# A change to a kernel

A Trainium2 kernel in raw Bass. Each change is traced through the code before it is run; then its result is given, and at the end why.

## The inputs

From the reference program:

~~~python
D_MODEL = 1024
BATCH = 1
SEQ = 1024
DEPTH = 1
N_MIXERS = 2
N_HGRN = (DEPTH + N_MIXERS - 1) // N_MIXERS
N_CONV = DEPTH // N_MIXERS
HGRN_EXPAND = 128
HGRN_HEADS = D_MODEL // HGRN_EXPAND
HGRN_DK = HGRN_EXPAND
HGRN_FDIM = HGRN_HEADS * HGRN_DK
HGRN_DV = D_MODEL // HGRN_HEADS
HGRN_CHUNK = 64
CONV_WIDTH = 31
FFN_CONV_WIDTH = 3
D_FF = 2816
N_MOD = 6
EPS = 1e-6
kernel_name = "hybrid_hgrn2_conformer_convffn_adaln"
_drawn_inputs = setup_inputs
def setup_inputs(seed: int = 0) -> dict:
    key = jax.random.key(seed)
    ks = jax.random.split(key, 24)
    D, F = D_MODEL, D_FF
    nrm = lambda k, shape, s: jax.random.normal(k, shape, jnp.float32) * s
    return {
        "x": nrm(ks[0], (BATCH, SEQ, D), 1.0),
        "c": nrm(ks[1], (BATCH, D), 1.0),
        "ada_w": nrm(ks[2], (DEPTH, D, N_MOD * D), 0.5 * D ** -0.5),
        "ada_b": nrm(ks[3], (DEPTH, N_MOD * D), 0.02),
        "pre_mix_g": 1.0 + nrm(ks[4], (DEPTH, D), 0.02),
        "post_mix_g": 1.0 + nrm(ks[5], (DEPTH, D), 0.02),
        "pre_ffn_g": 1.0 + nrm(ks[6], (DEPTH, D), 0.02),
        "post_ffn_g": 1.0 + nrm(ks[7], (DEPTH, D), 0.02),
        "hgrn_w_in": nrm(ks[8], (N_HGRN, D, 2 * HGRN_FDIM + 2 * D), D ** -0.5),
        "hgrn_lb_logits": nrm(ks[9], (DEPTH + 1, HGRN_FDIM), 1.0),
        "hgrn_gnorm_g": 1.0 + nrm(ks[10], (N_HGRN, HGRN_DV), 0.02),
        "hgrn_w_out": nrm(ks[11], (N_HGRN, D, D), D ** -0.5),
        "conv_w_in": nrm(ks[12], (N_CONV, D, 2 * D), D ** -0.5),
        "conv_b_in": nrm(ks[13], (N_CONV, 2 * D), 0.02),
        "conv_dw_w": nrm(ks[14], (N_CONV, CONV_WIDTH, D), CONV_WIDTH ** -0.5),
        "conv_dw_b": nrm(ks[15], (N_CONV, D), 0.02),
        "conv_ln_g": 1.0 + nrm(ks[16], (N_CONV, D), 0.02),
        "conv_ln_b": nrm(ks[17], (N_CONV, D), 0.02),
        "conv_w_out": nrm(ks[18], (N_CONV, D, D), D ** -0.5),
        "conv_b_out": nrm(ks[19], (N_CONV, D), 0.02),
        "ffn_w_up": nrm(ks[20], (DEPTH, D, 2 * F), D ** -0.5),
        "ffn_dw_w": nrm(ks[21], (DEPTH, FFN_CONV_WIDTH, 2 * F), FFN_CONV_WIDTH ** -0.5),
        "ffn_dw_b": nrm(ks[22], (DEPTH, 2 * F), 0.02),
        "ffn_w_down": nrm(ks[23], (DEPTH, F, D), F ** -0.5),
    }
def setup_inputs(seed=0):
    import zlib
    import numpy as np
    out = dict(_drawn_inputs(seed))
    spreads = {}
    factors = {'pre_mix_g': 7.453,
     'post_mix_g': 8.0,
     'pre_ffn_g': 20.739,
     'post_ffn_g': 34.09,
     'hgrn_gnorm_g': 8.0,
     'ffn_dw_b': 21.505}
    for name, (base, spread) in spreads.items():
        noise = np.random.default_rng([zlib.crc32(name.encode()), seed]).standard_normal(out[name].shape)
        drawn = base * np.exp(spread * noise) if base else spread * noise
        out[name] = __import__('jax').numpy.asarray(drawn.astype(out[name].dtype))
    for name, factor in factors.items():
        out[name] = (out[name] * factor).astype(out[name].dtype)
    return out
~~~

## The kernel

This version passes the check below. Parts that the changes do not touch are left out, as marked.

~~~python
from contextlib import ExitStack
import concourse.bass as bass
from concourse import mybir
ALU = mybir.AluOpType
ACT = mybir.ActivationFunctionType
F32 = mybir.dt.float32
F32R = mybir.dt.float32r
I32 = mybir.dt.int32
AX_X = mybir.AxisListType.X
P = 128
EPS = 1e-6
BANK = 512
class Tally:
    def __init__(self):
        self.base, self.n = 0, 0
    def up(self):
        self.n += 1
        return 1
    @property
    def now(self):
        return self.base + self.n
    def restart(self, base):
        self.base, self.n = base, 0
def hybrid_layer(nc, x, c, ada_w, ada_b, pre_mix_g, post_mix_g, pre_ffn_g, post_ffn_g,
                 w_in, lb_logits, gnorm_g, w_out, w_up, dw_w, dw_b, w_down, out):
    T, D = x.shape[1], x.shape[2]
    NT = T // P
    KD = D // P
    H = KD
    F = w_down.shape[1]
    FT = F // P
    TH = T // BANK
    LEVELS = 7
    MASKED = 5
    AC = BANK
    JH = KD // 2
    START_PIECES = 2 * D // AC
    PIECES = 6 * D // AC - START_PIECES
    CP = AC // P
# ... lines 40 to 47 left out
    Q_COL, F_COL, I_COL, G_COL = 0, D, 2 * D, 3 * D
    x1_rows = nc.dram_tensor("x_after_mixer", (NT, P, D), F32, kind="Internal").ap()
    ctx = ExitStack()
    with ctx:
        def sb(name, shape, dt=F32, where=None):
            return (where or ctx).enter_context(nc.sbuf_tensor(name, shape, dt))
        def sem(name):
            return ctx.enter_context(nc.semaphore(name))
        ident = sb("ident", [P, P])
        ones = sb("ones", [P, P])
        level_mask = sb("level_mask", [P, MASKED, P // 2])
        minus_half = sb("minus_half", [P, 8])
        VR = 7 * KD + 1
# ... lines 61 to 101 left out
        START_PE = 2
        START_COLS = [v * D + r * AC for r in range(2) for v in range(2)]
        start_acc = [ada_acc[:, :], states[:, 0:AC // P, :].rearrange("p n d -> p (n d)")]
        start_row = mod_flat[0:1, 0:AC]
        x_sb = oT
        vec_rows = tok[0:VR, 0, :]
        dw_rows = states[0:2 * FT, 0:4, :]
        h_f32 = [q_dec[:, 0:BANK], q_dec[:, BANK:T],
                 tok[:, 0:NT // 2, :].rearrange("p n d -> p (n d)"), tok[:, NT // 2:NT, :].rearrange("p n d -> p (n d)")]
        head.close()
        project = ExitStack()
        slabs = sb("slabs", [P, 3, D], F32, project)
        WO_EARLY = 5
# ... lines 115 to 118 left out
        def wo_split(k, part):
            return wo_early[:, k, part, :] if k < WO_EARLY else wo_late[:, k - WO_EARLY, part, :]
# ... lines 121 to 125 left out
        raw.close()
        wd_split0 = sb("wd_split0", [P, 2, BANK], F32R, up)
        wd_raw01 = sb("wd_raw01", [P, 2, BANK], F32, up)
        up_split = sb("up_split", [P, 2, 2, KD, P], F32R, up)
        act = sb("act", [P, FT, T], F32, up)
# ... lines 131 to 135 left out
        a_split1 = sb("a_split1", [P, 2, T], F32R, down)
        wd_split1 = sb("wd_split1", [P, 2, BANK], F32R, down)
        a_split2 = sb("a_split2", [P, 2, T], F32R, down)
        wd_split2 = sb("wd_split2", [P, 2, BANK], F32R, down)
        wd_raw23 = sb("wd_raw23", [P, 2, BANK], F32, down)
        y_gained = sb("y_gained", [P, NT, D], F32, down)
        down.close()
# ... lines 143 to 146 left out
        POOL_TILES = (1, 4)
        squares = act[:, NT:NT + NT // 2, :].rearrange("p n (two d) -> p (n two) d", two=2)
        ps = ctx.enter_context(nc.psum_tensor("ps", [P, 8, BANK], F32))
        def pair(n):
            return ps[:, 2 * n:2 * n + 2, :].rearrange("p a b -> p (a b)")
        UNITS = [(r * (KD // 2) + n, half) for r in range(2) for half in range(2) for n in range(KD // 2)]
        UNIT_BANK = [4, 5, 6, 2, 3] + [4 + u % 3 for u in range(NT + KD - 5)]
        UNIT_BEFORE = [max([v for v in range(u) if UNIT_BANK[v] == UNIT_BANK[u]], default=None)
                       for u in range(NT + KD)]
        TAKES = LEVELS + 2
        def masks(n):
            return 2 * n if n <= 2 else n + 2
# ... lines 159 to 181 left out
        c_sig = sem("c_sig")
        x_squared = sem("x_squared")
        x_mean = sem("x_mean")
        x_normed = sem("x_normed")
# ... lines 186 to 259 left out
        def _(sp):
# ... lines 261 to 270 left out
            def load_w(n, col):
                sp.dma_start(w_raw[:, n % 2, :, :], w_in_cols[:, :, col]).then_inc(w_in_arrived[n % 2], 16)
            def load_piece(p):
                for s in range(2):
                    if not isinstance(p, int) or p > 0:
                        sp.wait_ge(ada_used, 2 * p - 1 + s)
                    sp.dma_start(ada_raw[:, s, :, :], ada_cols[:, s * JH:(s + 1) * JH,
                                                               bass.ts(p + START_PIECES, AC)]).then_inc(ada_in[s], 16)
                    if s == 1:
                        if not isinstance(p, int) or p > 0:
                            sp.wait_ge(ada_summed, p)
                        sp.dma_start(ada_bias[:, :], ada_b[:, bass.ts(p + START_PIECES, AC)]).then_inc(ada_in[1], 16)
            for i in range(NT):
                sp.dma_start(x_sb[:, i, :], x_rows[i]).then_inc(x_in[i], 16)
            for m in range(2 * START_PIECES):
                before = m - len(ada_slot)
# ... lines 287 to 341 left out
            for kk in range(4):
                if kk == 0:
                    sp.wait_ge(up_lo[1], FT)
                if kk == 2:
                    sp.wait_ge(upped[1], FT)
                sp.dma_start(wd_raw[kk], w_down_rows[kk, :, 0:BANK]).then_inc(wd_in[kk], 16)
            with sp.Fori(1, FT // 4) as m:
                for s in range(4):
                    sp.wait_ge(wd_lo, 4 * m + s - 3)
                    sp.dma_start(wd_raw[s], w_down_rows[4 * m + s, :, 0:BANK]).then_inc(wd_in[s], 16)
            for s in range(2):
                sp.wait_ge(wd_lo, FT + s - 5)
                sp.dma_start(wd_raw[s], w_down_rows[FT - 2 + s, :, 0:BANK]).then_inc(wd_in[s], 16)
            for s in range(2):
                sp.wait_ge(wd_lo, FT + s - 3)
                sp.dma_start(wd_raw[2 + s], w_down_rows[s, :, BANK:D]).then_inc(wd_in[2 + s], 16)
            def load_right(m, s):
                sp.wait_ge(wd_lo, FT + 4 * m + s - 1)
                sp.dma_start(wd_raw[s], w_down_rows[4 * m + s + 2, :, BANK:D]).then_inc(wd_in[s], 16)
            with sp.Fori(0, FT // 4 - 2) as m:
                for s in range(4):
# ... lines 363 to 379 left out
        def _(pool):
            own = Tally()
            pool.memset(ident[:, :], 0.0).then_inc(pool_own, own.up())
            pool.memset(level_mask[:, :, :], 1.0).then_inc(pool_own, own.up())
            pool.memset(ones[:, :], 1.0).then_inc(consts_made, 1)
            pool.memset(minus_half[:, :], -0.5).then_inc(consts_made, 1)
            pool.wait_ge(pool_own, own.now)
# ... lines 387 to 426 left out
        def _(sa):
            for i in range(NT):
                sa.wait_ge(x_in[i], 16)
                if i > 0:
                    sa.wait_ge(x_squared, i)
                sa.activation(pair(0), x_sb[:, i, :], ACT.Square,
                              accum_out=tiny[:, 5, i:i + 1]).then_inc(x_squared, 1)
                if i == 1:
                    sa.wait_ge(lb_shifted, 1)
                    sa.activation(stat[:, 5:7, :], stat[:, 5:7, :], ACT.Exp).then_inc(lb_exp, 1)
                    sa.activation(cond[:, :], vec_cols[:, 0:KD], ACT.Sigmoid).then_inc(c_sig, 1)
            def split_w(n, s, load):
                sa.wait_ge(w_in_arrived[s], 16 * load)
                if not isinstance(n, int) or n >= 2:
                    sa.wait_ge(projected, n - 1)
                sa.activation(w_split[:, s, 0, :, :], w_raw[:, s, :, :], ACT.Copy).then_inc(w_hi, 1)
            def ada_row(p, dst):
                sa.wait_ge(ada_spread, p + 1)
                sa.activation(mod_flat[:, bass.ts(dst, AC)], ps[:, 6, :], ACT.Copy).then_inc(ada_rowed, 1)
            def copy_start(p):
                sa.wait_ge(start_rowed, p + 1)
                sa.activation(start_row, ps[0:1, 7, :], ACT.Copy).then_inc(start_copied, 1)
            copy_start(0)
            split_w(0, 0, 1)
            copy_start(1)
            for u, (k, half) in enumerate(UNITS):
# ... lines 453 to 455 left out
                if u >= 4:
                    sa.wait_ge(h_split, u - 3)
                for dst in (h_f32[u % 4], hT[:, 0, k, 0:BANK])[:2 - half]:
                    last = sa.activation(dst, ps[:, UNIT_BANK[u], :], ACT.Identity, bias=mix_shift[:, k:k + 1],
                                         scale=mix_scale[:, k:k + 1])
                last.then_inc(h_scaled, 1)
# ... lines 462 to 466 left out
            def sigmoid_f(h):
                sa.wait_ge(projected, 4 * h + 1)
                if not isinstance(h, int) or h > 0:
                    sa.wait_ge(sig_used, 3 * h)
                sa.activation(gate[:, :], pair(0), ACT.Sigmoid).then_inc(sig_done, 1)
            def head_front(h):
                sa.wait_ge(projected, 4 * h + 2)
                sa.wait_ge(sig_used, 3 * h + 1)
                sa.activation(gate[:, :], pair(1), ACT.Sigmoid).then_inc(sig_done, 1)
                split_w(4 * h + 3, 1, 2 * h + 2)
                sa.wait_ge(projected, 4 * h + 3)
                sa.wait_ge(sig_used, 3 * h + 2)
                sa.activation(gate[:, :], pair(0), ACT.Copy).then_inc(values_copied, 1)
            def head_values(h):
                sa.wait_ge(values_turned, h + 1)
                sa.activation(v_tok[:, :, :].rearrange("p n d -> p (n d)"), pair(3), ACT.Copy).then_inc(v_ready, 1)
            def sigmoid_g(h):
                sa.wait_ge(projected, 4 * h + 4)
                sa.activation(gate[:, :], pair(1), ACT.Sigmoid).then_inc(sig_done, 1)
            def head_keys(h):
                sa.wait_ge(keys_turned, h + 1)
                sa.activation(tok[:, :, :].rearrange("p n d -> p (n d)"), pair(3), ACT.Copy).then_inc(keys_ready, 1)
            def head_square(h):
                sa.wait_ge(o_ready, h + 1)
                sa.activation(tok[:, :, :].rearrange("p n d -> p (n d)"), pair(3), ACT.Square).then_inc(o_squared, 1)
# ... lines 492 to 504 left out
            def split_wo(k):
                sa.wait_ge(wo_in[k % 2], 16 * (k // 2 + 1))
                sa.activation(wo_split(k, 0), slabs[:, 1 + k % 2, :], ACT.Copy).then_inc(wo_hi, 1)
            def split_o(i, q):
                if not isinstance(i, int) or i > 0:
                    sa.wait_ge(o_used[q], i)
                sa.activation(o_split[:, q, 0, :, :],
                              oT[:, q * (KD // 2):(q + 1) * (KD // 2), bass.ts(i, P)],
                              ACT.Copy).then_inc(o_hi[q], 1)
# ... lines 514 to 527 left out
            def square_y(i, u):
                sa.wait_ge(o_used[1], i + 1)
                sa.activation(pair(3), pair(u), ACT.Square, accum_out=tiny[:, 6, 0:1]).then_inc(y_squared, 1)
            def scale_h2(i, ks=range(KD)):
                sa.wait_ge(x1_turned, i + 1)
                for k in ks:
                    done = sa.activation(norm_tile[:, k * P:(k + 1) * P], pair(2)[:, k * P:(k + 1) * P],
                                         ACT.Identity, bias=ffn_shift[:, k:k + 1], scale=ffn_scale[:, k:k + 1])
                done.then_inc(h2_scaled, 1)
            def norm_x1(i, u):
                sa.wait_ge(x1_made, i + 1)
                sa.activation(pair(3), mod_rows[:, 1 + u, :], ACT.Square,
                              accum_out=tiny[:, 7, 0:1]).then_inc(x1_squared, 1)
                if not isinstance(i, int) or i > 0:
                    sa.wait_ge(h2_split, i)
                sa.wait_ge(rooted, 2 + H + 2 * i + 2)
                sa.activation(norm_tile, mod_rows[:, 1 + u, :], ACT.Copy,
                              scale=stat[:, 3, 0:1]).then_inc(x1_normed, 1)
# ... lines 546 to 556 left out
            def mixer_tile(i, u):
                split_o(i + 1, 0)
                square_y(i, u)
                split_o(i + 1, 1)
                scale_h2(i - 1)
                norm_x1(i, u)
# ... lines 563 to 567 left out
            def split_up(j, s):
                sa.wait_ge(up_in[s], 16 * (j + 1))
                if not isinstance(j, int) or j > 0:
                    sa.wait_ge(upped[s], j)
                sa.activation(up_split[:, s, 0, :, :], up_raw[:, s, :, :], ACT.Copy).then_inc(up_hi[s], 1)
# ... lines 573 to 580 left out
            def first_tap(j, s, dst):
                ft = j + s * FT
                sa.wait_ge(upped[s], j + 1)
                if not isinstance(j, int) or j > 0:
                    sa.wait_ge(gated, j)
                sa.activation(dst, pair(s), ACT.Identity, bias=dw_cols[:, 3, bass.ds(ft, 1)],
                              scale=dw_cols[:, 2, bass.ds(ft, 1)]).then_inc(tap0[s], 1)
            def sigmoid_a(j):
                sa.wait_ge(conved[0], j + 1)
                sa.activation(sig_a, conv_a, ACT.Sigmoid).then_inc(a_sig, 1)
# ... lines 591 to 605 left out
            def split_down(kk, k, r, load, freed=lambda kk: kk - 1, s=None):
                s = r % 2 if s is None else s
                if freed:
                    sa.wait_ge(downed, freed(kk))
                sa.activation(a_split[s][:, 0, :], act[:, k, :], ACT.Copy).then_inc(a_hi, 1)
                sa.wait_ge(wd_in[r], 16 * load)
                sa.activation(wd_split[s][:, 0, :], wd_raw[r], ACT.Copy).then_inc(wd_hi, 1)
            def square_out(half, t):
                sa.wait_ge(y_bank, half * NT + t + 1)
                sa.activation(y_gained[:, t, 0:BANK] if half == 0 else squares[:, t, :], ps[:, t, :], ACT.Square,
                              accum_out=tiny[:, half, t:t + 1]).then_inc(out_squared, 1)
            sa.wait_ge(up_lo[1], FT)
# ... lines 618 to 647 left out
        def _(ve):
            own = Tally()
            def link(ins):
                ins.then_inc(dve_own, own.up())
                ve.wait_ge(dve_own, own.now)
            ve.wait_ge(vecs_turned, 1)
            ve.tensor_copy(vec_cols[:, :], ps[:, 4, 0:VR]).then_inc(vecs_copied, 1)
            ve.wait_ge(vecs_copied, 1)
            l0, l1 = vec_cols[:, 3 * KD:4 * KD], vec_cols[:, 4 * KD:5 * KD]
# ... lines 657 to 660 left out
            ve.wait_ge(dw_turned, 1)
            ve.tensor_copy(dw_cols[:, :, :].rearrange("p t n -> p (t n)"), ps[:, 5, 0:8 * FT]).then_inc(vecs_copied, 1)
            ve.wait_ge(lb_exp, 1)
            link(ve.tensor_tensor(stat[:, 7, :], e0, e1, ALU.add))
# ... lines 665 to 670 left out
            for r in range(2):
                some = slice(r * (NT // 2), (r + 1) * (NT // 2))
                ve.wait_ge(x_squared, (r + 1) * (NT // 2))
                ve.tensor_scalar(tiny[:, 0, some], tiny[:, 5, some], 1.0 / D, EPS,
                                 ALU.mult, ALU.add).then_inc(x_mean, 1)
                ve.wait_ge(rooted, r + 1)
                for i in range(r * (NT // 2), (r + 1) * (NT // 2)):
                    ve.tensor_scalar(x_sb[:, i, :], x_sb[:, i, :], stat[:, 0, i:i + 1], None,
                                     ALU.mult).then_inc(x_normed, 1)
            def split_w(n, s):
                ve.wait_ge(w_hi, n + 1)
                ve.tensor_tensor(w_split[:, s, 1, :, :], w_raw[:, s, :, :], w_split[:, s, 0, :, :].bitcast(F32),
                                 ALU.subtract).then_inc(w_lo, 1)
# ... lines 684 to 702 left out
            def start_piece(p):
                acc = start_acc[p % 2]
                ve.wait_ge(start_in[2 * p], 16)
                if p >= 2:
                    ve.wait_ge(start_rowed, p - 1)
                for j in range(KD - START_PE):
                    m = 2 * p + j // JH
                    if j == JH:
                        ve.wait_ge(start_in[m], 16)
                    src = ada_slot[m % len(ada_slot)][:, j % JH, :]
                    if j == 0:
                        ins = ve.tensor_scalar(acc, src, cond[:, j:j + 1], None, ALU.mult)
                    else:
                        ins = ve.scalar_tensor_tensor(out=acc, in0=src, scalar=cond[:, j:j + 1],
                                                      in1=acc, op0=ALU.mult, op1=ALU.add)
                    if j < KD - START_PE - 1:
                        link(ins)
                ins.then_inc(start_summed, 1)
            def start_mod(p):
                some = slice(p // 2 * CP, (p // 2 + 1) * CP)
                first = 5 * KD + p % 2 * KD + p // 2 * CP
                bias = vec_cols[:, first:first + CP]
                ve.wait_ge(start_turned, p + 1)
                if p % 2 == 0:
                    ve.tensor_tensor(mix_shift[:, some], ps[:, 7, 0:CP], bias, ALU.add).then_inc(mix_made, 1)
                else:
                    link(ve.scalar_tensor_tensor(out=mix_scale[:, some], in0=ps[:, 7, 0:CP], scalar=1.0, in1=bias,
                                                 op0=ALU.add, op1=ALU.add))
                    ve.tensor_tensor(mix_scale[:, some], mix_scale[:, some],
                                     vec_cols[:, KD:2 * KD][:, some], ALU.mult).then_inc(mix_made, 1)
            def modulation(shift, scale, gain):
                ve.tensor_copy(shift[:, :], ps[:, 1, 0:KD])
                return ve.scalar_tensor_tensor(out=scale[:, :], in0=ps[:, 1, KD:2 * KD], scalar=1.0, in1=gain,
                                               op0=ALU.add, op1=ALU.mult)
            def split_units(first, end):
                for u in range(first, end):
                    k, half = UNITS[u]
                    hi, lo = (hT[:, part, k, half * BANK:(half + 1) * BANK] for part in range(2))
                    ve.wait_ge(h_scaled, u + 1)
                    if half == 1:
                        link(ve.tensor_copy(hi, h_f32[u % 4]))
                    ve.tensor_tensor(lo, h_f32[u % 4], hi.bitcast(F32), ALU.subtract).then_inc(h_split, 1)
# ... lines 745 to 757 left out
            def forget(h):
                ve.wait_ge(sig_done, 3 * h + 1)
                ve.tensor_scalar(f_dec[:, :], gate[:, :], high[:, bass.ds(h, 1)], low[:, bass.ds(h, 1)],
                                 ALU.mult, ALU.add).then_inc(sig_used, 1)
            def chunks(ap):
                return ap[:, :].rearrange("p (c t) -> p c t", t=P)
            def halves(n):
                return pair(n + 1).rearrange("p (c g t) -> p c g t", g=2, t=P // 2)
            def mask_diagonal(n):
                some = slice(n - 1, P, 2)
                ve.copy_predicated(chunks(scores)[:, :, some],
                                   ident[:, some].bitcast(I32).unsqueeze(1).broadcast_to((P, NT, P // 2)),
                                   halves(n)[:, :, 0, :]).then_inc(masked, 1)
            def mask(n, bank_n):
                half = 1 << (n - 1)
                if n > MASKED:
                    for b in range(P // (2 * half)):
                        left = 2 * b * half
                        last = ve.tensor_copy(
                            chunks(scores)[left:left + half, :, left + half:left + 2 * half],
                            ps[left:left + half, bank_n, :].rearrange(
                                "p (c t) -> p c t", t=P // 2)[:, :, b * half:(b + 1) * half])
                    last.then_inc(masked, 1)
                    return
                ve.copy_predicated(
                    scores[:, :].rearrange("p (n two w) -> p n two w", two=2, w=half)[:, :, 1, :],
                    level_mask[:, n - 1, :].bitcast(I32).unsqueeze(1).broadcast_to((P, NT, P // 2)),
                    ps[:, bank_n, :].rearrange("p (n w) -> p n w", w=half) if n > 2 else
                    halves(n)[:, :, 1, :]).then_inc(masked, 1)
            TOTAL_AT = [None, 0] + [T - (T >> (j - 1)) for j in range(2, LEVELS + 1)]
            def total(j):
                n = T >> j
                return f_dec[:, :] if j == 0 else totals[:, TOTAL_AT[j]:TOTAL_AT[j] + n]
            def next_total(j):
                tj = total(j).rearrange("p (n two) -> p n two", two=2)
                ve.tensor_tensor(total(j + 1).unsqueeze(2), tj[:, :, 0:1], tj[:, :, 1:2], ALU.mult)
# ... lines 794 to 818 left out
            def head_start(h):
                ve.wait_ge(sig_used, 3 * h + 1)
                ve.tensor_scalar(k_dec[:, :], f_dec[:, :], -1.0, 1.0, ALU.mult, ALU.add)
                ve.wait_ge(sig_done, 3 * h + 2)
                ve.tensor_tensor(q_act[:, :], pair(1), gate[:, :], ALU.mult).then_inc(sig_used, 1)
                ve.wait_ge(sig_used, 3 * h + 2)
                ve.tensor_tensor(q_dec[:, :], q_act[:, :], f_dec[:, :], ALU.mult).then_inc(decayed, 1)
                split_w(4 * h + 3, 1)
                for n in (1, 2):
                    take_level(h, n)
            def gate_out(h):
                ve.wait_ge(sig_done, 3 * h + 3)
                ve.tensor_tensor(g_act[:, :], pair(1), gate[:, :], ALU.mult).then_inc(sig_used, 1)
            def head_states(h):
                tot = total(LEVELS)
                kv = pair(2).rearrange("p (c d) -> p c d", d=P)
                ve.wait_ge(chunk_kv, h + 1)
                link(ve.tensor_copy(states[:, 0, :], kv[:, 0, :]))
                for ch in range(1, NT - 1):
                    ins = ve.scalar_tensor_tensor(out=states[:, ch, :], in0=states[:, ch - 1, :],
                                                  scalar=tot[:, ch:ch + 1], in1=kv[:, ch, :],
                                                  op0=ALU.mult, op1=ALU.add)
                    if ch < NT - 2:
                        link(ins)
                ins.then_inc(states_ready, 1)
            def head_norm(h, meanwhile=()):
                o = pair(3).rearrange("p (c d) -> p c d", d=P)
                ve.wait_ge(o_squared, h + 1)
                link(ve.reduce_sum(tiny[:, 2, :], tok[:, :, :], axis=AX_X))
                ve.tensor_scalar(tiny[:, 1, :], tiny[:, 2, :], 1.0 / P, EPS, ALU.mult, ALU.add).then_inc(o_mean, 1)
                for step in meanwhile:
                    step()
                ve.wait_ge(rooted, h + 3)
                ve.tensor_tensor(tok[:, :, :], o, stat[:, 1, :].unsqueeze(2).broadcast_to((P, NT, P)),
                                 ALU.mult).then_inc(o_normed, 1)
            def head_end(h):
                ve.wait_ge(o_turned, h + 1)
                ve.wait_ge(sig_used, 3 * h + 3)
                ve.scalar_tensor_tensor(out=oT[:, h, :], in0=pair(2), scalar=vec_cols[:, 7 * KD:VR],
                                        in1=g_act[:, :], op0=ALU.mult, op1=ALU.mult).then_inc(head_out, 1)
# ... lines 859 to 879 left out
            def split_wo(k):
                ve.wait_ge(wo_hi, k + 1)
                ve.tensor_tensor(wo_split(k, 1), slabs[:, 1 + k % 2, :], wo_split(k, 0).bitcast(F32),
                                 ALU.subtract).then_inc(wo_lo, 1)
            def split_o(i, q):
                ve.wait_ge(o_hi[q], i + 1)
                ve.tensor_tensor(o_split[:, q, 1, :, :],
                                 oT[:, q * (KD // 2):(q + 1) * (KD // 2), bass.ts(i, P)],
                                 o_split[:, q, 0, :, :].bitcast(F32), ALU.subtract).then_inc(o_lo[q], 1)
# ... lines 889 to 918 left out
            def make_x1(i, u, times):
                x1 = mod_rows[:, 1 + u, :]
                ve.wait_ge(y_squared, i + 1)
                ve.tensor_scalar(tiny[:, 2, 0:1], tiny[:, 6, 0:1], 1.0 / D, EPS,
                                 ALU.mult, ALU.add).then_inc(y_mean, 1)
                if not isinstance(times, int) or times > 0:
                    ve.wait_ge(x1_stored[u], 16 * times)
                ve.wait_ge(rooted, 2 + H + 2 * i + 1)
                link(ve.scalar_tensor_tensor(out=x1, in0=pair(u), scalar=stat[:, 2, 0:1], in1=mod_rows[:, 0, :],
                                             op0=ALU.mult, op1=ALU.mult))
                ve.wait_ge(xt_in[u], 16 * (times + 1))
                ve.tensor_tensor(x1, x1, slabs[:, 1 + u, :], ALU.add).then_inc(x1_made, 1)
            def mean_x1(i):
                ve.wait_ge(x1_squared, i + 1)
                ve.tensor_scalar(tiny[:, 3, 0:1], tiny[:, 7, 0:1], 1.0 / D, EPS,
                                 ALU.mult, ALU.add).then_inc(x1_mean, 1)
            def split_h2(i, ks=slice(0, KD), scaled=1):
                h2 = norm_tile.rearrange("p (k t) -> p k t", t=P)[:, ks]
                hi, lo = hT[:, 0, ks, bass.ts(i, P)], hT[:, 1, ks, bass.ts(i, P)]
                ve.wait_ge(h2_scaled, i + scaled)
                link(ve.tensor_copy(hi, h2))
                ve.tensor_tensor(lo, h2, hi.bitcast(F32), ALU.subtract).then_inc(h2_split, 1)
# ... lines 941 to 943 left out
            def mixer_tile(i, u, times):
                split_o(i + 1, 0)
                make_x1(i, u, times)
                split_o(i + 1, 1)
                split_h2(i - 1)
                mean_x1(i)
# ... lines 950 to 958 left out
            def split_up(j, s):
                ve.wait_ge(up_hi[s], j + 1)
                ve.tensor_tensor(up_split[:, s, 1, :, :], up_raw[:, s, :, :],
                                 up_split[:, s, 0, :, :].bitcast(F32), ALU.subtract).then_inc(up_lo[s], 1)
# ... lines 963 to 969 left out
            def more_taps(j, s, dst):
                ft = j + s * FT
                ve.wait_ge(tap0[s], j + 1)
                link(ve.scalar_tensor_tensor(out=dst[:, 1:T], in0=pair(s)[:, 0:T - 1],
                                             scalar=dw_cols[:, 1, bass.ds(ft, 1)], in1=dst[:, 1:T],
                                             op0=ALU.mult, op1=ALU.add))
                ve.scalar_tensor_tensor(out=dst[:, 2:T], in0=pair(s)[:, 0:T - 2],
                                        scalar=dw_cols[:, 0, bass.ds(ft, 1)], in1=dst[:, 2:T],
                                        op0=ALU.mult, op1=ALU.add).then_inc(conved[s], 1)
            def gate_ffn(j):
                ve.wait_ge(conved[1], j + 1)
                link(ve.tensor_tensor(conv_b, conv_b, conv_a, ALU.mult))
                ve.wait_ge(a_sig, j + 1)
                ve.tensor_tensor(act[:, j, :], conv_b, sig_a, ALU.mult).then_inc(gated, 1)
            base, per = own.now, 3
            with ve.Fori(0, FT - 1) as j:
                own.restart(base + j * per)
                more_taps(j, 0, conv_a)
                split_up(j + 1, 0)
                more_taps(j, 1, conv_b)
                split_up(j + 1, 1)
                gate_ffn(j)
                assert own.n == per
            own.restart(base + (FT - 1) * per)
            more_taps(FT - 1, 0, conv_a)
            def split_down(kk, k, r, s=None):
                s = r % 2 if s is None else s
                ve.wait_ge(a_hi, kk + 1)
                ve.tensor_tensor(a_split[s][:, 1, :], act[:, k, :], a_split[s][:, 0, :].bitcast(F32),
                                 ALU.subtract).then_inc(a_lo, 1)
                ve.wait_ge(wd_hi, kk + 1)
                ve.tensor_tensor(wd_split[s][:, 1, :], wd_raw[r], wd_split[s][:, 0, :].bitcast(F32),
                                 ALU.subtract).then_inc(wd_lo, 1)
            split_down(0, 0, 0)
            more_taps(FT - 1, 1, conv_b)
            split_down(1, 1, 1)
            gate_ffn(FT - 1)
            split_down(2, 2, 2)
            split_down(3, 3, 3)
            with ve.Fori(1, FT // 4) as m:
                for r in range(4):
                    split_down(4 * m + r, 4 * m + r, r)
            split_down(FT - 2, FT - 2, 0)
            split_down(FT - 1, FT - 1, 1)
            split_down(FT, 0, 2)
            g2 = mod_rows[:, 3, :]
            for t in range(NT):
                ve.wait_ge(out_squared, t + 1)
                ve.tensor_tensor(y_gained[:, t, 0:BANK], ps[:, t, :], g2[:, 0:BANK], ALU.mult).then_inc(left_kept, 1)
            split_down(FT + 1, 1, 3)
            ve.tensor_scalar(tiny[:, 5, :], tiny[:, 0, :], 1.0 / D, EPS, ALU.mult, ALU.add).then_inc(left_mean, 1)
            with ve.Fori(0, FT // 4 - 1) as m:
                for r in range(4):
                    split_down(FT + 2 + 4 * m + r, 4 * m + r + 2, r)
            for r in range(3):
                split_down(2 * FT - 4 + r, FT - 4 + r, r)
            split_down(2 * FT - 1, FT - 1, 3, 2)
            def finish(t):
                ve.wait_ge(right_kept, t + 1)
                ve.wait_ge(out_rooted, t + 1)
                ve.wait_ge(x1_back[t], 16)
                ve.scalar_tensor_tensor(out=out_sb[:, t, :], in0=y_gained[:, t, :], scalar=stat[:, 4, t:t + 1],
                                        in1=out_sb[:, t, :], op0=ALU.mult, op1=ALU.add).then_inc(out_made, 1)
            ve.wait_ge(left_mean, 1)
            for t in range(NT):
                ve.wait_ge(out_squared, NT + t + 1)
                ve.tensor_tensor(y_gained[:, t, BANK:D], ps[:, t, :], g2[:, BANK:D], ALU.mult).then_inc(right_kept, 1)
                ve.scalar_tensor_tensor(out=tiny[:, 4, t:t + 1], in0=tiny[:, 1, t:t + 1], scalar=1.0 / D,
                                        in1=tiny[:, 5, t:t + 1], op0=ALU.mult, op1=ALU.add).then_inc(out_mean, 1)
                if t > 0 and t - 1 not in POOL_TILES:
                    finish(t - 1)
            finish(NT - 1)
        @block.tensor
        def _(pe):
            HI, LO = 0, 1
            PARTS = ((HI, HI), (HI, LO), (LO, HI))
            def turn(dst, src, n=P):
                return pe.transpose(dst, src, ident[0:n, 0:n])
            pe.wait_ge(consts_made, 3 + MASKED + 1)
            pe.wait_ge(vec_in, 16 * 6)
            turn(ps[:, 4, 0:VR], vec_rows, VR).then_inc(vecs_turned, 1)
            pe.wait_ge(dw_in, 32)
            for t in range(4):
                last = turn(ps[:, 5, 2 * FT * t:2 * FT * (t + 1)], dw_rows[:, t, :], 2 * FT)
            last.then_inc(dw_turned, 1)
            def spread(p):
                pe.wait_ge(ada_summed, p + 1)
                pe.matmul(ps[:, 6, :], ones[:, :], ada_acc[:, :], start=True, stop=True).then_inc(ada_spread, 1)
            def turn_mods(row):
                for v in range(2):
                    for k in range(KD):
                        last = turn(ps[:, 1, v * KD + k:v * KD + k + 1],
                                    mod_rows[0:1, row + v, k * P:(k + 1) * P], 1)
                last.then_inc(mod_turned, 1)
            def project_tile(s, half, k):
                for n, (a, b) in enumerate(PARTS):
                    last = pe.matmul(ps[:, 2 * s + half, :], w_split[:, s, a, k, :],
                                     hT[:, b, k, half * BANK:(half + 1) * BANK],
                                     start=(k == 0 and n == 0), stop=(k == KD - 1 and n == 2))
                return last
            def project_quarter(s, half, kh, done=None):
                for k in range(kh * (KD // 2), (kh + 1) * (KD // 2)):
                    last = project_tile(s, half, k)
                if done is not None:
                    last.then_inc(done, 1)
            def group(s, quarter, n, freed=None, count=None):
                if quarter == 0:
                    pe.wait_ge(w_lo, n + 1)
                    if freed is not None:
                        pe.wait_ge(freed, count)
                project_quarter(s, quarter // 2, quarter % 2, projected if quarter == 3 else None)
            def chunk(ap, ch):
                return ap[:, ch * P:(ch + 1) * P]
            def level(h, n, bank_n, masked_n=None):
                half = 1 << (n - 1)
                pe.wait_ge(decayed, 8 * h + n)
                if masked_n is not None:
                    pe.wait_ge(masked, TAKES * h + masks(masked_n))
                for ch in range(NT):
                    if n <= 2:
                        fours = q_rows[:, :, n - 1 + ch * P:n - 1 + (ch + 1) * P].rearrange(
                            "p g (n w) -> p g n w", w=2 * n)
                        last = pe.matmul(chunk(pair(n + 1), ch), chunk(k_dec, ch), fours[:, :, :, 0:n],
                                         start=True, stop=True)
                        continue
                    if n <= MASKED:
                        moving = chunk(q_dec, ch).rearrange("p (n two w) -> p n two w", two=2, w=half)[:, :, 1, :]
                        last = pe.matmul(ps[:, bank_n, ch * (P // 2):(ch + 1) * (P // 2)], chunk(k_dec, ch), moving,
                                         start=True, stop=True)
                        continue
                    for b in range(P // (2 * half)):
                        left, at = 2 * b * half, ch * (P // 2) + b * half
                        last = pe.matmul(ps[left:left + half, bank_n, at:at + half],
                                         chunk(k_dec, ch)[:, left:left + half],
                                         chunk(q_dec, ch)[:, left + half:left + 2 * half], start=True, stop=True)
                last.then_inc(scored, 1)
            def turn_values(h):
                pe.wait_ge(values_copied, h + 1)
                pe.wait_ge(masked, TAKES * h + masks(2))
                for ch in range(NT):
                    last = turn(chunk(pair(3), ch), chunk(gate, ch))
                last.then_inc(values_turned, 1)
            def turn_keys(h):
                pe.wait_ge(decayed, 8 * h + 8)
                pe.wait_ge(v_ready, h + 1)
                for ch in range(NT):
                    last = turn(chunk(pair(3), ch), chunk(k_dec, ch))
                last.then_inc(keys_turned, 1)
            def keys_values(h):
                pe.wait_ge(keys_ready, h + 1)
                pe.wait_ge(masked, TAKES * h + TAKES)
                for ch in range(NT - 1):
                    last = pe.matmul(chunk(pair(2), ch), tok[:, ch, :], v_tok[:, ch, :], start=True, stop=True)
                last.then_inc(chunk_kv, 1)
            def outputs(h):
                pe.wait_ge(ada_rowed, h + 1)
                pe.wait_ge(states_ready, h + 1)
                for ch in range(NT):
                    last = pe.matmul(chunk(pair(3), ch), chunk(scores, ch), v_tok[:, ch, :],
                                     start=True, stop=(ch == 0))
                    if ch > 0:
                        last = pe.matmul(chunk(pair(3), ch), chunk(q_dec, ch), states[:, ch - 1, :],
                                         start=False, stop=True)
                last.then_inc(o_ready, 1)
            def turn_outputs(h):
                pe.wait_ge(o_normed, h + 1)
                for ch in range(NT):
                    last = turn(chunk(pair(2), ch), tok[:, ch, :])
                last.then_inc(o_turned, 1)
            def turn_unit(u):
                k, half = UNITS[u]
                pe.wait_ge(x_normed, (half + 1) * (NT // 2))
                if UNIT_BEFORE[u] is not None:
                    pe.wait_ge(h_scaled, UNIT_BEFORE[u] + 1)
                for n in range(NT // 2):
                    last = turn(ps[:, UNIT_BANK[u], n * P:(n + 1) * P],
                                x_sb[:, half * (NT // 2) + n, k * P:(k + 1) * P])
                last.then_inc(x_turned, 1)
            def start_piece(p):
                m = 2 * p + 1
                row = ps[0:1, 7, :]
                pe.wait_ge(start_in[m], 16)
                if p > 0:
                    pe.wait_ge(mix_made, p)
                for k in range(KD - START_PE, KD):
                    pe.matmul(row, cond[:, k:k + 1], ada_slot[m % len(ada_slot)][:, k - JH, :],
                              start=(k == KD - START_PE), stop=False)
                pe.wait_ge(start_summed, p + 1)
                pe.matmul(row, ones[:, 0:1], start_acc[p % 2], start=False, stop=True).then_inc(start_rowed, 1)
            def turn_start(p):
                pe.wait_ge(start_copied, p + 1)
                for tile in range(CP):
                    last = turn(ps[:, 7, tile:tile + 1], start_row[:, tile * P:(tile + 1) * P], 1)
                last.then_inc(start_turned, 1)
            def start_products(s, half, ks):
                pe.wait_ge(w_lo, s + 1)
                for k in ks:
                    if s == 0:
                        pe.wait_ge(h_split, UNITS.index((k, half)) + 1)
                    last = project_tile(s, half, k)
                if (half, k) == (1, KD - 1):
                    last.then_inc(projected, 1)
            first, second = range(KD // 2), range(KD // 2, KD)
            pe.wait_ge(vecs_copied, 2)
            for u in range(4):
                turn_unit(u)
            pe.matmul(ps[:, 7, :], ones[:, :], x_sb[:, 0, 0:BANK], start=True, stop=True)
            turn_unit(4)
            pe.wait_ge(cond_made, 1)
            start_piece(0)
            turn_start(0)
            start_piece(1)
            turn_start(1)
            for u in (5, 6, 7):
                turn_unit(u)
            start_piece(2)
            start_products(0, 0, first)
            turn_start(2)
            for u in (8, 9, 10):
                turn_unit(u)
            start_products(1, 0, first)
            start_piece(3)
            start_products(0, 1, first[:1])
            turn_start(3)
            start_products(0, 1, first[1:])
            turn_unit(11)
            start_products(1, 1, first[:2])
            turn_unit(12)
            start_products(1, 1, first[2:])
            turn_unit(13)
            start_products(0, 0, second[:1])
            turn_unit(14)
            start_products(0, 0, second[1:2])
            turn_unit(15)
            start_products(0, 0, second[2:])
            start_products(0, 1, second)
            start_products(1, 0, second)
            start_products(1, 1, second)
            def head_first_half(h):
                for quarter in range(4):
                    group(0, quarter, 4 * h + 2, sig_done, 3 * h + 1)
                    if quarter == 1:
                        level(h, 1, None)
                    if quarter == 2:
                        level(h, 2, None)
                    if quarter == 3:
                        level(h, 3, 4, 1)
                for quarter in range(4):
                    group(1, quarter, 4 * h + 3, sig_used, 3 * h + 2)
                    if quarter == 0:
                        turn_values(h)
                        level(h, 4, 5)
                    if quarter == 1:
                        level(h, 5, 4, 3)
                    if quarter == 2:
                        level(h, 6, 5, 4)
                    if quarter == 3:
                        level(h, 7, 4, 5)
            with pe.Fori(0, H - 1) as h:
                head_first_half(h)
                for quarter in range(4):
                    group(0, quarter, 4 * h + 4, values_copied, h + 1)
                    if quarter == 0:
                        turn_keys(h)
                    if quarter == 1:
                        keys_values(h)
                    if quarter == 2:
                        spread(h)
                    if quarter == 3:
                        outputs(h)
                for quarter in range(4):
                    group(1, quarter, 4 * h + 5, sig_used, 3 * h + 3)
                    if quarter == 2:
                        turn_outputs(h)
            def mix_out(i, u, q, kqs=range(KD // 2), first=False):
                pe.wait_ge(o_lo[q], i + 1)
                for kq in kqs:
                    k = q * (KD // 2) + kq
                    if first:
                        pe.wait_ge(wo_lo, k + 1)
                    for half in range(2):
                        for n, (a, b) in enumerate(PARTS):
                            last = pe.matmul(ps[:, 2 * u + half, :], o_split[:, q, a, kq, :],
                                             wo_split(k, b)[:, half * BANK:(half + 1) * BANK],
                                             start=(k == 0 and n == 0), stop=(k == KD - 1 and n == 2))
                if kqs[-1] == KD // 2 - 1:
                    last.then_inc(o_used[q], 1)
            last_head = H - 1
            head_first_half(last_head)
            pe.wait_ge(v_ready, H)
            spread(PIECES - 1)
            pe.wait_ge(ada_rowed, PIECES)
            turn_keys(last_head)
            turn_mods(1)
            keys_values(last_head)
            pe.wait_ge(mods_made, 2)
            mix_out(0, 0, 0, range(0, 2), True)
            outputs(last_head)
            mix_out(0, 0, 0, range(2, 4), True)
            pe.wait_ge(sig_used, 3 * H)
            mix_out(1, 1, 0, range(0, 1))
            turn_outputs(last_head)
            mix_out(1, 1, 0, range(1, 3))
            mix_out(0, 0, 1, first=True)
            mix_out(1, 1, 0, range(3, 4))
            mix_out(1, 1, 1)
            def turn_x1(i):
                pe.wait_ge(x1_normed, i + 1)
                for k in range(KD):
                    last = turn(chunk(pair(2), k), chunk(norm_tile, k))
                last.then_inc(x1_turned, 1)
            turn_x1(0)
            with pe.Fori(0, NT // 2 - 1) as ii:
                for u in range(2):
                    i = 2 * ii + 2 + u
                    pe.wait_ge(x1_made, 2 * ii + u + 1)
                    for q in range(2):
                        mix_out(i, u, q)
                    turn_x1(i - 1)
            def up_half(s, half, done=None, ks=range(KD)):
                for k in ks:
                    for n, (a, b) in enumerate(PARTS):
                        last = pe.matmul(ps[:, 2 * s + half, :], up_split[:, s, a, k, :],
                                         hT[:, b, k, half * BANK:(half + 1) * BANK],
                                         start=(k == 0 and n == 0), stop=(k == KD - 1 and n == 2))
                if done is not None:
                    last.then_inc(done, 1)
            pe.wait_ge(x1_made, NT - 1)
            pe.wait_ge(up_lo[0], 1)
            pe.wait_ge(h2_split, NT // 2)
            up_half(0, 0)
            pe.wait_ge(x1_made, NT)
            pe.wait_ge(up_lo[1], 1)
            up_half(1, 0, ks=range(0, KD // 2))
            turn_x1(NT - 1)
            up_half(1, 0, ks=range(KD // 2, KD))
            pe.wait_ge(h2_split, NT)
            up_half(0, 1, ks=range(0, KD // 2))
            pe.wait_ge(h2_split, NT + 1)
            up_half(0, 1, upped[0], range(KD // 2, KD))
            up_half(1, 1, upped[1])
            with pe.Fori(1, FT) as j:
                for s in range(2):
                    pe.wait_ge(up_lo[s], j + 1)
                    pe.wait_ge(conved[s], j)
                    up_half(s, 0)
                    up_half(s, 1, upped[s])
            def down_tile(s, t, start, stop):
                for n, (a, b) in enumerate(PARTS):
                    last = pe.matmul(ps[:, t, :], a_split[s][:, a, t * P:(t + 1) * P], wd_split[s][:, b, :],
                                     start=(start and n == 0), stop=(stop and n == 2))
                return last
            def down_step(kk, s):
                pe.wait_ge(wd_lo, kk + 1)
                for t in range(NT):
                    last = down_tile(s, t, False, False)
                last.then_inc(downed, 1)
            def down_half(half):
                base = half * FT
                pe.wait_ge(wd_lo, base + 1)
                for t in (4, 5, 6, 7, 0, 1, 2, 3) if half == 0 else range(NT):
                    if half == 1:
                        pe.wait_ge(left_kept, t + 1)
                    elif t in (0, 2):
                        pe.wait_ge(conved[t // 2], FT)
                    last = down_tile(0, t, True, False)
                last.then_inc(downed, 1)
                down_step(base + 1, 1)
                with pe.Fori(1, FT // 2 - 2) as kk:
                    for s in range(2):
                        down_step(base + 2 * kk + s, s)
                down_step(base + FT - 4, 0)
                if half == 0:
                    down_step(base + FT - 3, 1)
                    down_step(base + FT - 2, 0)
                    pe.wait_ge(wd_lo, base + FT)
                    for t in range(NT):
                        down_tile(1, t, False, True).then_inc(y_bank, 1)
                    return
                ready = {1: FT - 2, 0: FT - 1, 2: FT}
                for s, t in ([(1, t) for t in range(5)] + [(0, t) for t in range(3)] + [(2, t) for t in range(3)] +
                             [(0, 3), (2, 3), (0, 4), (2, 4)] + [(s, t) for t in range(5, NT) for s in (1, 0, 2)]):
                    if s in ready:
                        pe.wait_ge(wd_lo, base + ready.pop(s))
                    last = down_tile(s, t, False, s == 2)
                    if s == 2:
                        last.then_inc(y_bank, 1)
            down_half(0)
            down_half(1)
_INS = ["x", "c", "ada_w", "ada_b", "pre_mix_g", "post_mix_g", "pre_ffn_g", "post_ffn_g", "hgrn_w_in",
        "hgrn_lb_logits", "hgrn_gnorm_g", "hgrn_w_out", "ffn_w_up", "ffn_dw_w", "ffn_dw_b", "ffn_w_down"]
def kernel(**inputs):
    import numpy as _np
    import concourse.bacc as _bacc
    from concourse import mybir as _mybir
    from concourse.bass_utils import run_bass_kernel_spmd as _run
    nc = _bacc.Bacc("TRN2", target_bir_lowering=False, num_devices=1)
    arrays, args = {}, []
    for name in _INS:
        a = _np.ascontiguousarray(inputs[name])
        arrays[f"in_{name}"] = a
        args.append(nc.dram_tensor(f"in_{name}", a.shape, _mybir.dt.from_np(a.dtype), kind="ExternalInput").ap())
    shape = arrays["in_x"].shape
    args.append(nc.dram_tensor("out_x", shape, _mybir.dt.from_np(_np.dtype("float32")), kind="ExternalOutput").ap())
    hybrid_layer(nc, *args)
    r = _run(nc, [arrays], core_ids=[0])
    return r.results[0]["out_x"]
~~~

## The check

Each version is built for the chip and then run in the instruction-level simulator with its race detector on. The run must end, and the outputs must be finite and agree with the reference within bounds. A version can fail by a data race, a semaphore race, a deadlock, NaN or inf, wrong values, a read of memory that it has not written, or a refusal by the build. The simulator fills memory that was never written with NaN and refuses most reads of bytes that still belong to an earlier tile.

## Change 1, to the kernel above

~~~diff
--- before.py
+++ after.py
@@ -1169,17 +1169,23 @@
                     last = project_tile(s, half, k)
                 if (half, k) == (1, KD - 1):
                     last.then_inc(projected, 1)
+            def keep_warm(n):
+                for _ in range(n):
+                    pe.matmul(ps[:, 1, :], ones[:, :], x_sb[:, 0, 0:BANK], start=True, stop=True)
             first, second = range(KD // 2), range(KD // 2, KD)
             pe.wait_ge(vecs_copied, 2)
             for u in range(4):
                 turn_unit(u)
-            pe.matmul(ps[:, 7, :], ones[:, :], x_sb[:, 0, 0:BANK], start=True, stop=True)
+            keep_warm(1)
             turn_unit(4)
             pe.wait_ge(cond_made, 1)
             start_piece(0)
             turn_start(0)
+            keep_warm(3)
             start_piece(1)
+            keep_warm(1)
             turn_start(1)
+            keep_warm(3)
             for u in (5, 6, 7):
                 turn_unit(u)
             start_piece(2)
~~~

### Trace

1. Diff, in order.
 - New helper `keep_warm(n)`: n fp32 matmuls, `ones` by `x_sb[:, 0, 0:BANK]`, into `ps[:, 1, :]` (bank 1), start and stop both true, with no wait and no increment.
 - Between `turn_unit(3)` and `turn_unit(4)`, the single matmul into bank 7 becomes `keep_warm(1)`, so its target moves to bank 1.
 - `keep_warm(3)` is added after `turn_start(0)`.
 - `keep_warm(1)` is added between `start_piece(1)` and `turn_start(1)`.
 - `keep_warm(3)` is added after `turn_start(1)`, before units 5, 6, 7.

2. Operand legality. The output is [128, 512] fp32, exactly one 2 KiB bank. `ones` is [128, 128] and the moving operand [128, 512], the same shapes as the removed matmul. The helper is defined before its first call, and no tensor is allocated. Nothing for the build to refuse here.

3. Are the inputs written? `ones` comes from the Pool memset that increments `consts_made`, and PE waits `consts_made` at `3 + MASKED + 1` = 9 beforehand. `x_sb[:, 0, :]` is rewritten in place by the `ve.tensor_scalar(...)` that increments `x_normed`. Unit 0 has half 0, so `turn_unit(0)` waits `x_normed` >= 4, which covers tile 0. The next printed writer of these bytes under `oT` is `head_end`, much later. The reads are sound.

4. Who else touches bank 1 at the start? `pair(0)` is `ps[:, 0:2, :]`, banks 0 and 1. ScalarE runs `sa.activation(pair(0), x_sb[:, i, :], ACT.Square, accum_out=...)` for i = 0 to 7, incrementing `x_squared` each time. Every trip writes all of bank 1, on 128 partitions. The old target, bank 7, was outside this.

5. Question: are all eight squares ordered before the first `keep_warm(1)`? `UNITS` begins r=0, half=0, n=0..3, so units 0 to 3 are (0,0), (1,0), (2,0), (3,0). Each waits `(half + 1) * (NT // 2)` = 4 on `x_normed`. `UNIT_BANK` gives them banks 4, 5, 6, 2, all first uses, so `UNIT_BEFORE` is None and no `h_scaled` wait is added. Before them come `vecs_copied` >= 2, `vec_in`, `dw_in` and `consts_made`.

6. Chain behind `x_normed` = 4. For r=0 VectorE waits `x_squared` >= 4, increments `x_mean` to 1, waits `rooted` >= 1, and normalises tiles 0 to 3. `x_squared` = 4 covers squares i = 0..3. Square 4 waits `x_in[4]` and `x_squared` >= 4; squares 5, 6, 7 follow with their own loads. VectorE waits `x_squared` >= 8 only for r=1, after the four increments PE has used. The `vecs_copied` copies precede `lb_exp` on VectorE and carry no fact about squares 4 to 7. The producer of `rooted` is left out, so no extra wait is assumed there.

7. Consequence. PE can pass `turn_unit(3)` at `x_normed` = 4 and write bank 1 while ScalarE writes bank 1 for i = 4..7. There is no wait in either direction. Queue order orders nothing across two engines. The Trainium skill's PSUM page says that a TensorE write and a ScalarE write in one bank and quadrant at once raise `PSUM_COLLISION`; here all four quadrants overlap. That neither product is read does not order the writes.

8. Does `turn_unit(4)` close it? Unit 4 is (0, 1), waiting `x_normed` >= 8, which implies `x_squared` >= 8. It is issued after `keep_warm(1)`, so it protects only the later calls.

9. Later calls. After `turn_start(0)`: all squares are finished and bank 1 has PE as sole printed user. The call inside piece 1 sits after its group's final `stop=True` in bank 7; `start=True` clears bits of bank 1 only, so the row that `copy_start(1)` reads is intact. The last three come before units 5 to 7, in banks 6, 4, 5.

10. Does junk in bank 1 survive? `start_products(0, 1, first[:1])` reaches `project_tile(0, 1, 0)`, bank 1, with `start=True` at k=0, n=0, so it overwrites. TensorE matmuls complete in program order per the skill's TensorE page. Values and NaN are safe here.

11. Deadlock: no wait or count changed. The bank-7 write removed was read by nobody, and `start_piece(0)` begins with `start=True`, so that removal is harmless.

12. Weighing. The one fault is the first `keep_warm(1)` against the squares of tiles 4 to 7 in bank 1, a pair unordered by every printed wait. Actual overlap depends on timing, but the missing order does not. A data race is forecast; the remaining doubt is the hidden producer of `rooted`.

Verdict before the run: it fails with a data race (chance of passing: 10 in 100).

### Result

The version failed with a data race.

~~~text
PsumBankConflict: PSUM bank conflict (core 0): PE WRITE(ps) and the earlier Activation WRITE(ps) both use PSUM bank 1, partitions 0-31, and nothing orders them: the earlier instruction is Activation instruction #10 and engine PE is only synchronized with Activation instructions through #6.
Prior Instruction I-514 : ACT Activation wait:S[x_squared]>=7 out=[dt.float32@ps_set:[[4096, 128], [1, 1024]], dt.float32@tiny_set+47:[[64, 128], [1, 1]]] in=[dt.float32@oT_set+7168:[[8192, 128], [1, 1024]], 0, 1, 0] func=ActivationFunctionType.Square  update:S[x_squared]++1
Current Instruction I-2247 :  PE Matmult out=[dt.float32@ps_set+512:[[4096, 128], [1, 512]]] in=[dt.float32@oT_set:[[8192, 128], [1, 512]], dt.float32@ones_set:[[128, 128], [1, 128]]] start_tensor_calc=True stop_tensor_calc=True tile_size=(128, 128) tile_position=(0, 0) 
~~~

## Trying a fix

Steps 6 and 7 found this. The Activation's `x_squared` >= 7 and `oT` offset 7168 = 7 * 1024 identify square 7, instruction #10; #6 is square 3, the last that PE's `x_normed` >= 4 covers. The first warm-up needs a bank free of squares.

~~~diff
--- before.py
+++ after.py
@@ -1170,12 +1170,12 @@
                 if (half, k) == (1, KD - 1):
                     last.then_inc(projected, 1)
-            def keep_warm(n):
+            def keep_warm(n, bank=1):
                 for _ in range(n):
-                    pe.matmul(ps[:, 1, :], ones[:, :], x_sb[:, 0, 0:BANK], start=True, stop=True)
+                    pe.matmul(ps[:, bank, :], ones[:, :], x_sb[:, 0, 0:BANK], start=True, stop=True)
             first, second = range(KD // 2), range(KD // 2, KD)
             pe.wait_ge(vecs_copied, 2)
             for u in range(4):
                 turn_unit(u)
-            keep_warm(1)
+            keep_warm(1, 7)
             turn_unit(4)
             pe.wait_ge(cond_made, 1)
~~~

The first call again targets bank 7, as in the passing version, and `start_piece(0)` overwrites it with a starting matmul. The remaining calls use bank 1 after `turn_unit(4)` has waited for `x_normed` >= 8, behind all eight squares; `project_tile` later starts that bank afresh. No count or wait changes. A left-out user of bank 1 is the remaining risk, and a small one. Chance of passing: 94 in 100.

The patched version passed the check.

The run confirms that moving the first warm-up matmul to bank 7 clears the bank conflict with no second fault behind it; the patched version was not run on a chip. The patch cures the fault by removing the shared bank. It adds no wait. All the added calls stay, and only the first call's move to bank 1 is given up. No other printed call needs mending. One sentence of the try says too much: `start_piece(0)` overwrites only the row `ps[0:1, 7, :]` of bank 7. The rest of the first product stays there, and `turn_start` writes the columns that `start_mod` reads.

## Why change 1 failed

The rule is the message's bank conflict: accesses by two engines to one PSUM bank and quadrant, reads or writes, need an order, even where nobody reads the product. The Trainium skill's PSUM page states the same for the chip: such accesses at once raise `PSUM_COLLISION`, and the run ends with status 1004. The fault is therefore real on a chip whenever the two writes overlap. Before the change, bank 7 protected the line, since in PSUM the squares write only `pair(0)`.

The trace in hindsight. The forecast was right. Steps 4 to 7 decided it: bank 1 lies in `pair(0)`, and `x_normed` = 4 proves four squares only. The message confirms the pair, naming the square of tile 7 among the four that step 7 left open. Step 8 rightly limits the fault to the first call, because unit 4 waits `x_normed` >= 8. The patched version, in which only the first call changes its bank, agrees. Step 6 left open the producer of `rooted`; PE being synchronized only through #6 settles that it added no sufficient order. Step 12's remaining doubt closes with it.

One detail of step 9 is false: it puts units 5 to 7 in banks 6, 4, 5. `UNIT_BANK` appends `4 + u % 3` with u counted from 0, so these units use banks 4, 5, 6. None of these is bank 1, so the verdict does not depend on it.

To carry over. When a dummy matmul is moved to another PSUM bank, list every read and write by another engine in that bank and the quadrants the matmul writes, wider views such as `pair(0)` included, and check that waits order each of them before the matmul or after it; an unread result does not excuse the overlap.
